# A change to a kernel

A Trainium2 kernel in Tile. Each change is traced through the code before it is run; then its result is given, and at the end why.

## The inputs

From the reference program:

~~~python
D_MODEL = 1024
BATCH = 1
SEQ = 512
DEPTH = 2
EPS = 1e-6
DA_HEADS = 8
DA_QK_DIM = 64
DA_V_DIM = 2 * DA_QK_DIM
DA_WIDTH = DA_HEADS * DA_V_DIM
Q_BLOCK = 128
ML_HEADS = 4
ML_QK_DIM = 128
ML_V_DIM = 256
ML_WIDTH = ML_HEADS * ML_V_DIM
ML_CHUNK = 128
CONV_WIDTH = 4
SG_GROUPS = 8
SG_CHUNK = 128
SG_WIDTH = 2 * D_MODEL
SG_GROUP_DIM = SG_WIDTH // SG_GROUPS
EVEN_SIZES = (
    DA_HEADS * 2 * DA_QK_DIM,
    DA_HEADS * 2 * DA_QK_DIM,
    DA_WIDTH,
    DA_WIDTH,
    2 * ML_HEADS * ML_QK_DIM,
    ML_WIDTH,
    ML_HEADS,
    ML_HEADS,
    ML_WIDTH,
    ML_WIDTH,
)
EVEN_IN = sum(EVEN_SIZES)
ODD_SIZES = (SG_WIDTH, SG_WIDTH, SG_WIDTH)
ODD_IN = sum(ODD_SIZES)
DEPTH_2 = 1
N_META = 16
CONV_WIDTH_2 = 3
D_CONV = D_MODEL
CONV_GROUPS = 16
SB_HEAD_DIM = 64
SB_HEADS = 16
D_ATTN = SB_HEADS * SB_HEAD_DIM
N_BRANCH = 2
D_IN = 3 * D_CONV + 3 * D_ATTN + N_BRANCH * D_MODEL
D_FF = 2816
RMS_EPS = 1e-6
_drawn_inputs = setup_inputs
def setup_inputs(seed=0):
    out = dict(first_inputs(seed))
    for name, value in second_inputs(seed + 1).items():
        if name != "x":
            out[name + "_2"] = value
    return out
def setup_inputs(seed=0):
    import zlib
    import numpy as np
    out = dict(_drawn_inputs(seed))
    spreads = {}
    factors = {'l0_b_igate': 64.0,
     'l0_conv_b': 3.16,
     'l0_lambda_q2': 5.565,
     'l0_lambda_k2': 27.493,
     'b_gate_2': 8.0,
     'l0_lambda_q1': 64.0,
     'l0_lambda_k1': 64.0}
    for name, (base, spread) in spreads.items():
        noise = np.random.default_rng([zlib.crc32(name.encode()), seed]).standard_normal(out[name].shape)
        drawn = base * np.exp(spread * noise) if base else spread * noise
        out[name] = __import__('jax').numpy.asarray(drawn.astype(out[name].dtype))
    for name, factor in factors.items():
        out[name] = (out[name] * factor).astype(out[name].dtype)
    return out
~~~

## The kernel

This version passes the check below. Parts that the changes do not touch are left out, as marked.

~~~python
import itertools
from contextlib import ExitStack
import concourse.bass as bass
import concourse.tile as tile
from concourse import mybir
from concourse._compat import with_exitstack
F32 = mybir.dt.float32
F32R = mybir.dt.float32r
BF16 = mybir.dt.bfloat16
AF = mybir.ActivationFunctionType
ALU = mybir.AluOpType
AX = mybir.AxisListType
PSUM = bass.MemoryType.PSUM
EPS = 1e-6
MARK = lambda n: None
NEG = -1.0e30
SET_LN_EXP = 6
SET_GELU = 11
SET_SIGMOID = 2
D = 1024
S = 512
KT = 8
META = 16
L2 = 528
Q0 = 12
NQ = 516
HQ = 258
FF = 2816
@with_exitstack
def kernel_body(ctx: ExitStack, tc: tile.TileContext, a, out):
    nc = tc.nc
    V, A, G, T = nc.vector, nc.scalar, nc.gpsimd, nc.tensor
    pp = ctx.enter_context(tc.tile_pool(name="pp", bufs=1, space=PSUM))
    dr = ctx.enter_context(tc.tile_pool(name="dr", bufs=1, space=bass.MemoryType.DRAM))
    const = ctx.enter_context(tc.tile_pool(name="const", bufs=1))
    xsp = ctx.enter_context(tc.tile_pool(name="xsp", bufs=18))
    wrp = ctx.enter_context(tc.tile_pool(name="wrp", bufs=3))
    wsp = ctx.enter_context(tc.tile_pool(name="wsp", bufs=3))
    nrm = ctx.enter_context(tc.tile_pool(name="nrm", bufs=1))
    def load_set(set_id):
        ins = mybir.InstLoadActFuncSet(
            name=nc.get_next_instruction_name(), act_func_set_id=set_id,
            engine=mybir.EngineType.Activation, ins=[], outs=[])
        tc.keep_in_program_order(A.add_instruction(ins))
    rings = {}
    def banks(**kinds):
        rings.clear()
        rings.update((kind, itertools.cycle(ids)) for kind, ids in kinds.items())
    def pst(kind, n=512, name="ps"):
        return pp.tile([128, n], F32, tag=f"b{next(rings[kind])}", name=name)
    banks(mm=(0, 1, 2), at=(3, 4, 5, 6, 7))
    def split(src, hi, lo):
        A.copy(hi, src)
        V.tensor_tensor(lo, src, hi.bitcast(F32), op=ALU.subtract)
    def split_scaled(src, sc, hi, lo):
        A.activation(hi, src, AF.Copy, scale=sc)
        V.scalar_tensor_tensor(lo, src, sc, hi.bitcast(F32), op0=ALU.mult, op1=ALU.subtract)
    def load_w(w, k0, nk, c0, ncol):
        raw = wrp.tile([128, nk, ncol], F32, tag="wraw", name="wraw")
        nc.sync.dma_start(raw, w[k0 * 128:(k0 + nk) * 128, c0:c0 + ncol].rearrange("(k p) c -> p k c", p=128))
        return raw
    def split_w(raw, pool=None, tag=""):
        pool = pool or wsp
        sh = list(raw.shape)
        hi = pool.tile(sh, F32R, tag="whi" + tag, name="whi")
        lo = pool.tile(sh, F32R, tag="wlo" + tag, name="wlo")
        split(raw, hi, lo)
        return hi, lo
    def mm3(ps, ah, al, bh, bl, first, last, **kw):
        T.matmul(ps, lhsT=ah, rhs=bh, start=first, stop=False, **kw)
        T.matmul(ps, lhsT=ah, rhs=bl, start=False, stop=False, **kw)
        T.matmul(ps, lhsT=al, rhs=bh, start=False, stop=last, **kw)
    def w_cols(w, c0, n):
        for c in range(c0, c0 + n, 128):
            yield split_w(load_w(w, 0, KT, c, 128))
    def proj(wt, xs, c0, n):
        ps = pst("mm", n)
        wh, wl = wt
        for k in range(KT):
            mm3(ps, wh[:, k, :], wl[:, k, :], xs[k][0][:, c0:c0 + n], xs[k][1][:, c0:c0 + n], k == 0, k == KT - 1)
        return ps
    def ctile(shape, dt=F32, name="c"):
        return const.tile(shape, dt, tag=name, name=name)
    MARK('init')
    load_set(SET_LN_EXP)
    ones = ctile([128, 128], name="ones")
    G.memset(ones, 1.0)
    ident = ctile([128, 128], name="ident")
    G.affine_select(ident, ones, pattern=[[1, 128]], compare_op=ALU.is_equal, fill=0.0, base=0, channel_multiplier=-1)
    identb = ctile([128, 128], BF16, name="identb")
    A.copy(identb, ident)
    epsc = ctile([128, 1], name="epsc")
    G.memset(epsc, EPS)
    def mask(name, n, base, cm, step, op, fill):
        m = ctile([128, n], BF16, name=name)
        f = new_acc()[:, :n]
        G.memset(f, 0.0)
        G.affine_select(f, f, pattern=[[step, n]], compare_op=op, fill=fill, base=base, channel_multiplier=cm)
        A.copy(m, f)
        return m
# ... lines 101 to 106 left out
    CUTS = (0, 42, 115, 213)
# ... lines 108 to 113 left out
    def load_params(rows, c0, n, eng):
        for nm, m in vecs:
            if c0 <= col0[nm] < c0 + n:
                src = a[nm]
                if len(src.shape) == 3:
                    src = src.rearrange("o k c -> (o k) c")
                src = src.rearrange("k (r c) -> (k r) c" if len(src.shape) == 2 else "(r c) -> r c", c=128)
                r = col0[nm] - c0
                eng.dma_start(rows[r:r + m, :], src)
    def put_params(rows, c0, n):
        ps = pst("at", 128, "ps_p")
        T.transpose(ps[:, :n], rows[:n, :], ident[:n, :n])
        V.tensor_copy(pcol[:, c0:c0 + n], ps[:, :n])
    def pv(name, i):
        c = col0[name] + i
        return pcol[:, c:c + 1]
    hd = dr.tile([KT, 128, L2], F32, name="hd")
    h = [None] * KT
    def new_h(pool):
        for i in range(KT):
            h[i] = pool.tile([128, L2], F32, tag=f"h{i}", name=f"h{i}")
    def load_h(pool, c0, n):
        new_h(pool)
        for i in range(KT):
            nc.sync.dma_start(h[i][:, c0:c0 + n], hd[i][:, c0:c0 + n])
    def save_h(i, c0, n):
        nc.sync.dma_start(hd[i][:, c0:c0 + n], h[i][:, c0:c0 + n])
    def new_xs():
        return (xsp.tile([128, L2], F32R, tag="xs", name="xh"), xsp.tile([128, L2], F32R, tag="xs", name="xl"))
    def square_into(acc, src, c, first, add):
        if first:
            A.activation(acc[:, c], src, AF.Square)
        else:
            tag = "sq" if add is V else "sp"
            sq = nrm.tile([128, 272], F32, tag=tag, name="sq", bufs=2)[:, :c.stop - c.start]
            A.activation(sq, src, AF.Square)
            add.tensor_tensor(acc[:, c], acc[:, c], sq, op=ALU.add)
    def make_xs(i, x_, gname, c0, c, acc):
        hs = h[i][:, c0 + c.start:c0 + c.stop]
        split_scaled(hs, pv(gname, i), x_[0][:, c], x_[1][:, c])
        square_into(acc, hs, c, i == 0, G)
    def rsqrt_rows(ps, dst, width):
        A.activation(dst, ps, AF.Ln, scale=1.0 / width, bias=epsc[:ps.shape[0], 0:1])
        A.activation(dst, dst, AF.Exp, scale=-0.5)
    def new_acc():
        return nrm.tile([128, L2], F32, tag="acc", name="acc", bufs=2)
    def stats_bc(acc, r, width, cuts, kind="at"):
        for c in cuts:
            ps = pst(kind, c.stop - c.start, "ps_st")
            T.matmul(ps, lhsT=ones, rhs=acc[:, c], start=True, stop=True)
            rsqrt_rows(ps, r[:, c], width)
    def stats_tok(acc, r, width, ts):
        ps = pst("at", 4, "ps_rt")
        for t in ts:
            T.matmul(ps[:, t:t + 1], lhsT=acc[:, t * 128:(t + 1) * 128], rhs=ones[:, 0:1], start=True, stop=True)
        c = slice(ts[0], ts[-1] + 1)
        rsqrt_rows(ps[:, c], r[:, c], width)
    def new_rb():
        return nrm.tile([128, L2], F32, tag="rbc", name="rbc", bufs=2)
    def new_rt():
        return nrm.tile([128, 4], F32, tag="rtok", name="rtok")
    def sigmoid_exp(d, pool, tag, bufs, n):
        s = pool.tile([128, n], F32, tag=tag, name="sg", bufs=bufs)
        V.tensor_scalar(s, d, -80.0, None, op0=ALU.max)
        A.activation(s, s, AF.Exp, scale=-1.0)
        A.activation(s, s, AF.Ln, bias=1.0)
        A.activation(s, s, AF.Exp, scale=-1.0)
        return s
    def evac_y(ps, yt, acc, i, c, gname):
        A.activation(yt[:, c], ps, AF.Copy, scale=pv(gname, i))
        for o in range(c.start, c.stop, 272):
            e = min(o + 272, c.stop)
            square_into(acc, ps[:, o - c.start:e - c.start], slice(o, e), i == 0, V)
    def post_norm(yo, acc, r, c, hc0, then):
        stats_bc(acc, r, D, [c], "pn")
        for i in range(KT):
            (G if i % 4 == 3 else V).tensor_tensor(yo[i][:, c], yo[i][:, c], r[:, c], op=ALU.mult)
            hs = h[i][:, hc0 + c.start:hc0 + c.stop]
            V.tensor_tensor(hs, hs, yo[i][:, c], op=ALU.add)
            then(i)
    HALVES = (slice(0, 256), slice(256, 512))
    def out_proj(w, y, new_y, hp, yo, acc, gname, groups, order, done, ahead=0):
        HOLD = 8
        end = len(groups) - 1
        state = [None] * len(groups)
        held = []
        def mms(gi, j, m, wh, wl, yh, yl, c):
            mc = slice(m * 128, (m + 1) * 128)
            mm3(state[gi][0][m][:, c], wh[:, mc], wl[:, mc], yh[:, c], yl[:, c], j == 0, j == 15,
                skip_group_check=gi == end)
        def step(gi, j):
            m0, ids = groups[gi]
            n = len(ids)
            if j == 0:
                state[gi] = [[pp.tile([128, S], F32, tag=f"b{b}", name="ps_o") for b in ids], None]
# ... lines 209 to 211 left out
            if keep or j % nk == 0:
                state[gi][1] = split_w(load_w(w, k, nk, m0 * 128, n * 128), hp if keep else None,
                                       f"{j}" if keep else "")
            wh, wl = (x_[:, 0 if keep else j % nk, :] for x_ in state[gi][1])
            if keep:
                yh, yl = hp.tile([128, S], F32R, tag=f"yh{j}", name="yh"), new_y(F32R)
# ... lines 218 to 240 left out
    m_qs = mask("m_qs", 128, 0, 1, -1, ALU.is_ge, NEG)
    nlam = ctile([128, 1], name="nlam")
    da_g = ctile([128, 1], name="da_g")
    gif = ctile([4, 2], name="gif")
    wif = nrm.tile([128, 272], F32, tag="sp", name="wif", bufs=2)[:, :KT * 8].rearrange("p (k c) -> p k c", k=KT)
    sp = tc.alloc_tile_pool(name="start", bufs=1)
    rb, rt = new_rb(), new_rt()
    prow = [sp.tile([128, 128], F32, tag=f"prow{i}", name=f"prow{i}") for i in range(2)]
    xt = [sp.tile([128, D], F32, tag=f"xt{t}", name=f"xt{t}") for t in range(4)]
# ... lines 250 to 260 left out
    ps = pst("at", 128, "ps_p")
    T.transpose(ps[:, :KT], prow[1][:KT, :], ident[:KT, :KT])
    V.tensor_copy(pg, ps[:, :KT])
    xs = [new_xs() for _ in range(KT)]
    ss = sp.tile([128, 4], F32, tag="ss", name="ss")
    hdt = hd.rearrange("k p c -> p k c")
    for t in range(4):
        c = slice(t * 128, (t + 1) * 128)
        sqx = sp.tile([128, D], F32, tag="sqx", name="sqx")
        A.activation(sqx, xt[t], AF.Square, accum_out=ss[:, t:t + 1])
        rsqrt_rows(ss[:, t:t + 1], rt[:, t:t + 1], D)
        hs = sp.tile([128, KT, 128], F32, tag="hs", name="hs", bufs=2)
        for j in range(2):
            ps = pst("at", S, "ps_x")
            for i in range(4):
                T.transpose(ps[:, i * 128:(i + 1) * 128], xt[t][:, (4 * j + i) * 128:(4 * j + i + 1) * 128], ident)
            for i in range(4):
                split_scaled(ps[:, i * 128:(i + 1) * 128], pg[:, 4 * j + i:4 * j + i + 1],
# ... lines 279 to 281 left out
    ps = pst("at", S, "ps_rb")
    for t in range(4):
        dg = sp.tile([128, 128], F32, tag="dg", name="dg", bufs=2)
        G.tensor_scalar(dg, ident, rt[:, t:t + 1], None, op0=ALU.mult)
        T.matmul(ps[:, t * 128:(t + 1) * 128], lhsT=ones, rhs=dg, start=True, stop=True)
    rb = rb[:, :S]
    A.copy(rb, ps)
    put_params(prow[0], 0, CUTS[1])
    sp.release()
    def tok_proj(w, c0, xs, raw=None):
        halves = [split_w(raw[k // 4] if raw else load_w(w, k, 4, c0, 256)) for k in (0, 4)]
        for t in range(4):
            ps = pst("mm", 256, "ps_v")
            for k in range(KT):
                wh, wl = halves[k // 4]
                c = slice(t * 128, (t + 1) * 128)
                mm3(ps, xs[k][0][:, c], xs[k][1][:, c], wh[:, k % 4, :], wl[:, k % 4, :], k == 0, k == KT - 1)
            yield t, ps
    w = a["l0_w_in"]
    with ExitStack() as l0:
        yp = l0.enter_context(tc.tile_pool(name="y0", bufs=16, reuse_waits="tile"))
        y = {}
        def new_y(dt=F32):
            return yp.tile([128, S], dt, tag="y", name="y")
        lp = tc.alloc_tile_pool(name="ml", bufs=1, reuse_waits="tile")
        def lt(tag, bufs=1, n=S, dt=F32, p=128, name=None):
            return lp.tile([p, n] if isinstance(n, int) else [p] + list(n), dt, tag=tag, name=name or tag, bufs=bufs)
        def v_proj(c0):
            vh = lt("vh", 2, (4, 256), F32R)
            vl = lt("vl", 2, (4, 256), F32R)
            for t, ps in tok_proj(w, c0, xs):
                split_scaled(ps, rt[:, t:t + 1], vh[:, t, :], vl[:, t, :])
            return vh, vl
        def silu_gate(ps):
            z = lt("t", 2)
            V.tensor_tensor(z, ps, rb, op=ALU.mult)
            sg = sigmoid_exp(z, lp, "sg", 3, S)
            G.tensor_tensor(sg, sg, z, op=ALU.mult)
            return sg
        MARK('ML')
        banks(mm=(0, 1), st=(2, 3), cs=(4,), nd=(5, 6), at=(7,))
# ... lines 323 to 325 left out
        G.affine_select(selc, selc, pattern=[[1, 4], [0, 128]], compare_op=ALU.is_equal, fill=0.0, base=0,
                        channel_multiplier=-1)
# ... lines 328 to 331 left out
        G.affine_select(mf, mf, pattern=[[0, 4], [1, 128]], compare_op=ALU.is_ge, fill=-NEG, base=0,
                        channel_multiplier=-1)
# ... lines 334 to 340 left out
        ps = pst("st", S, "ps_g")
        for k in range(KT):
            mm3(ps[:36], wifh[:, k, :], wifl[:, k, :], xs[k][0][:, :S], xs[k][1][:, :S], k == 0, k == KT - 1)
        gr = []
        for i in range(2):
            t_ = lt(("zs", "zg")[i], p=4)
            V.tensor_tensor(t_, ps[32 * i:32 * i + 4, :], rb[0:4, :], op=ALU.mult)
            V.tensor_scalar(t_, t_, gif[:, i:i + 1], None, op0=ALU.add)
            gr.append(t_)
        ig, fg = gr
        lf = lt("so", p=4)
        A.activation(lf, fg, AF.Abs)
        A.activation(lf, lf, AF.Exp, scale=-1.0)
        A.activation(lf, lf, AF.Ln, bias=1.0)
        V.scalar_tensor_tensor(lf, fg, 0.0, lf, op0=ALU.min, op1=ALU.subtract)
        em, mrow, iw = lt("nt", p=4), lt("st", p=4), lt("dm", p=4)
# ... lines 357 to 362 left out
        V.tensor_tensor(ig, ig, em, op=ALU.subtract)
        for c in range(4):
# ... lines 365 to 368 left out
            V.tensor_tensor(mpv[:, c + 1:c + 2], em[:, e:e + 1], mrow[:, e:e + 1], op=ALU.add)
            A.activation(iw[:, cs], mrow[:, cs], AF.Exp, scale=-1.0, bias=mpv[:, c:c + 1])
        mrh, mrl = lt("mrh", p=4, dt=F32R), lt("mrl", p=4, dt=F32R)
        split(mrow, mrh, mrl)
        V.tensor_tensor(em, em, mrow, op=ALU.add)
        V.tensor_scalar(em, em, -80.0, None, op0=ALU.max)
        A.activation(em, em, AF.Exp, scale=-1.0)
        ps = pst("at", 64, "ps_ac").rearrange("p (i a b) -> p i a b", i=4, a=4)
        for i, src in enumerate((ig, em, iw)):
            for c in range(4):
                T.transpose(ps[:, i, c, :], src[:, c * 128:(c + 1) * 128], ident[:4, :4])
        ends = iw.rearrange("p (c l) -> p c l", c=4)[:, :, 127]
        for hd_ in range(4):
            T.matmul(ps[:, 3, hd_, :], lhsT=selc[:, hd_, :], rhs=ends, start=True, stop=True)
        cols = lt("cols", n=(4, 4, 4))
        V.tensor_copy(cols, ps)
        acol, ecol, dec = (cols[:, i] for i in (0, 1, 3))
        icol = lt("icol", n=(4, 4))
        V.tensor_scalar(icol, cols[:, 2], 128.0 ** -0.5, None, op0=ALU.mult)
        VW = 258
        vbuf = [[lt(f"v{i}{p}", n=(4, VW), dt=F32R) for p in "hl"] for i in range(2)]
        for vh, vl in vbuf:
            for x_ in (vh, vl):
                G.memset(x_[:, :, 256:].bitcast(F32), 0.0)
            A.copy(vh[:, :, 256:257], ones[:, :4].rearrange("p (a b) -> p a b", a=4))
        def qk_proj(c0, ti, nm):
            ps = proj(next(w_cols(w, c0, 128)), xs, 0, S)
# ... lines 396 to 399 left out
            for tp in range(1, 4):
                V.scalar_tensor_tensor(cv[:, tp:], t_[:, :S - tp], pv("l0_conv_w", (3 - tp) * 8 + ti),
                                       cv[:, tp:], op0=ALU.mult, op1=ALU.add)
            sg = sigmoid_exp(cv, lp, "sg", 2, S)
            G.tensor_tensor(cv, cv, sg, op=ALU.mult)
            th, tl = lt(nm + "h", 2, dt=F32R), lt(nm + "l", 2, dt=F32R)
            split(cv, th, tl)
            return th, tl, cv
        def others():
            for c0, c1 in zip(CUTS[1:], CUTS[2:]):
                rows = new_acc()[:, :128]
                load_params(rows, c0, c1 - c0, nc.sync)
                put_params(rows, c0, c1 - c0)
            V.tensor_scalar(da_g, pv("l0_da_head_g", 0), 1.0 - (0.8 - 0.6), None, op0=ALU.mult)
            hm = new_rb()[:, :KT * META].rearrange("p (a b) -> p a b", a=KT)
            for j in range(2):
# ... lines 416 to 418 left out
                for i in range(4):
                    T.transpose(ps[:, i, :], mt[:, i * 128:(i + 1) * 128], ident[:META, :META])
                V.tensor_copy(hm[:, 4 * j:4 * j + 4, :], ps)
            nc.sync.dma_start(hdt[:, :, :META], hm)
# ... lines 423 to 427 left out
            V.tensor_reduce(lamr[:, 0:2], la[:, 256:384].rearrange("p (a b) -> p a b", a=2), op=ALU.add, axis=AX.X)
            A.activation(lamr[:, 0:2], lamr[:, 0:2], AF.Exp)
            V.tensor_tensor(lamr[:, 2:3], lamr[:, 0:1], lamr[:, 1:2], op=ALU.subtract)
            V.tensor_scalar(lamr[:, 3:4], lamr[:, 2:3], 0.8 - 0.6, -1.0, op0=ALU.add, op1=ALU.mult)
            ps = pst("at", 4, "ps_lam")
            T.matmul(ps[:, 0:1], lhsT=ones[0:1, :], rhs=lamr[:, 3:4], start=True, stop=True)
            V.tensor_copy(nlam, ps[:, 0:1])
        def sig_(e):
            A.activation(e, e, AF.Exp, scale=-1.0)
            A.activation(e, e, AF.Ln, bias=1.0)
            A.activation(e, e, AF.Exp, scale=-1.0)
        for hd_ in range(4):
            vh, vl = vbuf[hd_ % 2]
            for t, ps in tok_proj(w, 5120 + 256 * hd_, xs, None if hd_ else wv0):
                split_scaled(ps, rt[:, t:t + 1], vh[:, t, :256], vl[:, t, :256])
            qh, ql, _ = qk_proj(4096 + 128 * hd_, hd_, "q")
            kh, kl, kf = qk_proj(4608 + 128 * hd_, 4 + hd_, "k")
            ps = pst("st", S, "ps_bc")
            for i, src in enumerate((mrh, mrl)):
                T.matmul(ps, lhsT=sel[:, hd_, :], rhs=src, start=i == 0, stop=False)
            T.matmul(ps, lhsT=identb, rhs=m_st.rearrange("p a b -> p (a b)"), start=False, stop=True)
            dm = lt("dm", 1)
            for c in range(4):
                cs = slice(c * 128, (c + 1) * 128)
                A.activation(dm[:, cs], ps[:, cs], AF.Exp, scale=-1.0, bias=acol[:, c, hd_:hd_ + 1])
            ps = pst("st", S, "ps_st")
            for c in range(4):
                cs = slice(c * 128, (c + 1) * 128)
                mm3(ps[:, cs], kh[:, cs], kl[:, cs], qh[:, cs], ql[:, cs], True, True)
            st_ = lt("st", 1)
            V.scalar_tensor_tensor(st_, ps, 128.0 ** -0.5, dm, op0=ALU.mult, op1=ALU.mult)
# ... lines 459 to 461 left out
            for c in range(3):
                T.transpose(ps[:, c, :], kf[:, c * 128:(c + 1) * 128], ident)
            kwh, kwl = lt("kwh", n=(3, 128), dt=F32R), lt("kwl", n=(3, 128), dt=F32R)
            for c in range(3):
                split_scaled(ps[:, c, :], dm[:, c * 128 + 127:c * 128 + 128], kwh[:, c, :], kwl[:, c, :])
            nt = lt("nt", 1, (4, VW))
            cprev = None
            for c in range(4):
                cs = slice(c * 128, (c + 1) * 128)
                pi = pst("nd", VW, "ps_i")
                mm3(pi, sth[:, cs], stl[:, cs], vh[:, c, :], vl[:, c, :], True, True)
                A.copy(nt[:, c, :], pi)
                if c > 0:
                    px = pst("nd", VW, "ps_x")
                    mm3(px, qh[:, cs], ql[:, cs], ch, cl, True, True)
                    V.scalar_tensor_tensor(nt[:, c, :], px, icol[:, c, hd_:hd_ + 1], nt[:, c, :], op0=ALU.mult, op1=ALU.add)
                if c < 3:
                    pc = pst("cs", VW, "ps_c")
                    mm3(pc, kwh[:, c, :], kwl[:, c, :], vh[:, c, :], vl[:, c, :], True, True)
                    cf = lt("cf", 2, VW)
                    if c == 0:
                        V.tensor_copy(cf, pc)
                    else:
                        V.scalar_tensor_tensor(cf, cprev, dec[:, hd_, c:c + 1], pc, op0=ALU.mult, op1=ALU.add)
                    ch, cl = lt("ch", 2, VW, F32R), lt("cl", 2, VW, F32R)
                    split(cf, ch, cl)
                    cprev = cf
            rd = lt("rd", 2, (3, 4))
            den = nt[:, :, 256]
            V.tensor_scalar(rd[:, 0], den, -1.0, None, op0=ALU.mult)
            V.tensor_tensor(rd[:, 0], rd[:, 0], den, op=ALU.max)
            V.tensor_tensor(rd[:, 0], rd[:, 0], ecol[:, :, hd_], op=ALU.max)
            V.reciprocal(rd[:, 0], rd[:, 0])
            so = lt("so", 1, (4, 256))
            for t, ps in tok_proj(w, 6152 + 256 * hd_, xs):
                V.tensor_scalar(so[:, t, :], ps, rt[:, t:t + 1], -80.0, op0=ALU.mult, op1=ALU.max)
            sig_(so)
            for c in range(4):
                V.scalar_tensor_tensor(so[:, c, :], nt[:, c, :256], rd[:, 0, c:c + 1], so[:, c, :], op0=ALU.mult, op1=ALU.mult)
                A.activation(nt[:, c, :256], so[:, c, :], AF.Square, accum_out=rd[:, 1, c:c + 1])
            rsqrt_rows(rd[:, 1], rd[:, 1], 256)
            zs, zg = lt("zs", 1, (4, 256)), lt("zg", 1, (4, 256))
            for t, ps in tok_proj(w, 7176 + 256 * hd_, xs):
                V.tensor_scalar(zs[:, t, :], ps, rt[:, t:t + 1], None, op0=ALU.mult)
                V.tensor_scalar(zg[:, t, :], zs[:, t, :], -80.0, None, op0=ALU.max)
            sig_(zg)
            G.tensor_tensor(zs, zs, zg, op=ALU.mult)
            for c in range(4):
                V.scalar_tensor_tensor(so[:, c, :], so[:, c, :], rd[:, 1, c:c + 1], zs[:, c, :], op0=ALU.mult, op1=ALU.mult)
            for m in range(2):
                ps = pst("at", S, "ps_y")
                for c in range(4):
                    T.transpose(ps[:, c * 128:(c + 1) * 128], so[:, c, m * 128:(m + 1) * 128], ident)
                y[8 + 2 * hd_ + m] = new_y()
                A.activation(y[8 + 2 * hd_ + m], ps, AF.Copy, scale=pv("l0_ml_head_g", m))
            if hd_ == 1:
                others()
        MARK('DA')
        lp.release()
        lp = tc.alloc_tile_pool(name="da", bufs=1, reuse_waits="tile")
        banks(mm=(0, 1), po=(2,), sc=(3, 4, 5), pt=(6, 7))
        streams = {nm: w_cols(w, base, D) for nm, base in (("q", 0), ("k", 1024), ("z", 3072))}
        for hd_ in range(8):
            j = hd_ % 2
            qk = {}
            for nm in "qk":
                ps = proj(next(streams[nm]), xs, 0, S)
                t_ = lt("t", 2)
                V.tensor_tensor(t_, ps, rb, op=ALU.mult)
                th, tl = lt(nm + "h", 2, dt=F32R), lt(nm + "l", 2, dt=F32R)
                split_scaled(t_, 0.125 if nm == "q" else 1.0, th, tl)
                qk[nm] = th, tl
            if j == 0:
                vh, vl = v_proj(2048 + 128 * hd_)
            qh, ql = qk["q"]
            kh, kl = qk["k"]
            po = pst("po", S, "ps_oT")
            for qb in range(4):
                n = (qb + 1) * 128
                qs = slice(qb * 128, n)
                sm = lt("sm", 8, 6)
                es = []
                for c in range(2):
                    pr = slice(64 * c, 64 * c + 64)
                    ps = pst("sc", S, "ps_s")
                    mm3(ps[:, :n], qh[pr, qs], ql[pr, qs], kh[pr, :n], kl[pr, :n], True, False)
                    T.matmul(ps[:, qs], lhsT=identb, rhs=m_qs, start=False, stop=True)
                    V.tensor_reduce(sm[:, c:c + 1], ps[:, :n], op=ALU.max, axis=AX.X, negate=True)
                    e = lt(("cv", "dm")[c], 3)
                    A.activation(e[:, :n], ps[:, :n], AF.Exp, bias=sm[:, c:c + 1], accum_out=sm[:, 2 + c:3 + c])
                    es.append(e)
                V.reciprocal(sm[:, 4:6], sm[:, 2:4])
                dg = lt("dg", 3, 128)
                G.tensor_scalar(dg, ident, sm[:, 4:5], None, op0=ALU.mult)
                V.tensor_scalar(sm[:, 5:6], sm[:, 5:6], sm[:, 2:3], nlam, op0=ALU.mult, op1=ALU.mult)
                V.scalar_tensor_tensor(es[0][:, :n], es[1][:, :n], sm[:, 5:6], es[0][:, :n],
                                       op0=ALU.mult, op1=ALU.add)
                pt = pst("pt", S, "ps_aT")
                for s in range(qb + 1):
                    ss = slice(s * 128, (s + 1) * 128)
                    T.matmul(pt[:, ss], lhsT=es[0][:, ss], rhs=dg, start=True, stop=True)
                ah, al = lt("sth", 3, dt=F32R), lt("stl", 3, dt=F32R)
                split(pt[:, :n], ah[:, :n], al[:, :n])
                for s in range(qb + 1):
                    vc = slice(128 * j, 128 * j + 128)
                    ss = slice(s * 128, (s + 1) * 128)
                    mm3(po[:, qs], vh[:, s, vc], vl[:, s, vc], ah[:, ss], al[:, ss], s == 0, s == qb)
            o_ = y[hd_] = new_y()
            V.tensor_copy(o_, po)
            sq = lt("sq", 2)
            A.activation(sq, o_, AF.Square)
            ps = pst("pt", S, "ps_n")
            T.matmul(ps, lhsT=ones, rhs=sq, start=True, stop=True)
            rsqrt_rows(ps, sq, 128)
            V.scalar_tensor_tensor(o_, o_, da_g, sq, op0=ALU.mult, op1=ALU.mult)
            sg = silu_gate(proj(next(streams["z"]), xs, 0, S))
            V.tensor_tensor(o_, o_, sg, op=ALU.mult)
        lp.release()
        MARK('L0out')
        with tc.tile_pool(name="h1", bufs=1, reuse_waits="tile") as hp:
            load_h(hp, META, S)
            yo = [hp.tile([128, S], F32, tag=f"yo{i}", name=f"yo{i}") for i in range(KT)]
            acc, acc2 = new_acc(), new_acc()
            rn, rb, rt = new_rb(), new_rb(), new_rt()
            xs = []
            def done(c):
                if not xs:
                    xs.extend(new_xs() for _ in range(KT))
                banks(at=(0,), pn=(1,))
                post_norm(yo, acc, rn, c, META, lambda i: make_xs(i, xs[i], "l1_pre_g", META, c, acc2))
                for i in range(KT):
                    save_h(i, META + c.start, c.stop - c.start)
                stats_bc(acc2, rb, D, [c])
                stats_tok(acc2, rt, D, range(c.start // 128, c.stop // 128))
            out_proj(a["l0_w_out"], y, new_y, hp, yo, acc, "l0_post_g", ((0, (0, 1)), (2, (2, 3)), (4, (4, 5, 6, 7))),
                     [*range(8, 16), *range(8)], done, 12)
    MARK('L1')
    w = a["l1_w_in"]
    rb = rb[:, :S]
    banks(mm=(2, 3, 4, 5, 6, 7), at=(0, 1))
    load_set(SET_GELU)
    with ExitStack() as l1:
        yp = l1.enter_context(tc.tile_pool(name="y1", bufs=16))
        y = {}
        def new_y(dt=F32):
            return yp.tile([128, S], dt, tag="y", name="y")
        with tc.tile_pool(name="l1", bufs=1) as lp:
            def lt(tag, bufs=1, n=S, dt=F32, p=128, name=None):
                return lp.tile([p, n] if isinstance(n, int) else [p] + list(n), dt, tag=tag, name=name or tag, bufs=bufs)
            gv = [lt(f"gv{g}", 1, (4, 256)) for g in range(8)]
            ssq = lt("ssq", 1, (4, 8))
            for g in range(8):
                for t, ps in tok_proj(w, 2048 + 256 * g, xs):
                    A.activation(gv[g][:, t, :], ps, AF.Gelu_apprx_tanh, scale=rt[:, t:t + 1])
                    sqd = lt("sqd", 2, 256)
                    A.activation(sqd, gv[g][:, t, :], AF.Square, accum_out=ssq[:, t, g:g + 1])
            triu = lt("triu", 1, 128)
            G.affine_select(triu, ones, pattern=[[1, 128]], compare_op=ALU.is_ge, fill=0.0, base=0, channel_multiplier=-1)
            brow = lt("brow", 1, 1024, p=1)
            G.dma_start(brow, a["l1_b_spatial"].rearrange("(o g) t -> o (g t)", o=1))
            bsp = lt("bsp", 1, (8, 128))
            for i in range(2):
                ps = pst("at", S, "ps_b")
                T.matmul(ps, lhsT=ones[0:1, :], rhs=brow[:, i * 512:(i + 1) * 512], start=True, stop=True)
                A.copy(bsp[:, i * 4:(i + 1) * 4, :].rearrange("p a b -> p (a b)"), ps)
            rv = lt("rv", 1, 4)
            V.tensor_reduce(rv, ssq, op=ALU.add, axis=AX.X)
            load_set(SET_LN_EXP)
            rsqrt_rows(rv, rv, 2048)
            load_set(SET_GELU)
            MARK('L1b')
            banks(mm=(2, 3, 4), at=(0, 1, 5, 6, 7))
            for g in range(8):
                wsr = lt("wsr", 2, 128)
                G.dma_start(wsr, a["l1_w_spatial"][g])
                ps = pst("at", 128, "ps_ws")
                T.transpose(ps, wsr, ident)
                wm = lt("wm", 2, 128)
                V.tensor_tensor(wm, ps, triu, op=ALU.mult)
# ... lines 641 to 645 left out
                for m in range(2):
                    ps = pst("at", S, "ps_vs").rearrange("p (a b) -> p a b", a=4)
                    vh, vl = lt("vh", 2, (4, 128), F32R), lt("vl", 2, (4, 128), F32R)
                    for t in range(4):
                        vc = slice(m * 128, (m + 1) * 128)
                        split_scaled(gv[g][:, t, vc], rv[:, t:t + 1], vh[:, t, :], vl[:, t, :])
                        mm3(ps[:, t, :], vh[:, t, :], vl[:, t, :], wmh, wml, True, True)
                    t_ = lt("vs", 4, (4, 128))
                    V.scalar_tensor_tensor(t_, ps, pv("l1_sg_norm_g", 2 * g + m),
# ... lines 655 to 662 left out
                for m in range(2):
                    ps = proj(next(zw), xs, 0, S)
                    z, th = lt("z", 2), lt("th", 2)
                    V.tensor_tensor(z, ps, rb, op=ALU.mult)
                    A.activation(th, z, AF.Tanh, scale=0.5)
                    V.scalar_tensor_tensor(th, th, 1.0, z, op0=ALU.add, op1=ALU.mult)
                    y[2 * g + m] = new_y()
                    V.scalar_tensor_tensor(y[2 * g + m], th, 0.5, vs[m], op0=ALU.mult, op1=ALU.mult)
        MARK('L1out')
        load_set(SET_LN_EXP)
        with tc.tile_pool(name="h2", bufs=1, reuse_waits="tile") as hp:
            load_h(hp, 0, L2)
            yo = [hp.tile([128, S], F32, tag=f"yo{i}", name=f"yo{i}") for i in range(KT)]
# ... lines 676 to 678 left out
            def done(c):
                if not xs:
                    xs.extend(new_xs() for _ in range(KT))
                banks(at=(0,), pn=(1,))
                c2 = slice(c.start + META if c.start else 0, c.stop + META)
                post_norm(yo, acc, rn, c, META, lambda i: make_xs(i, xs[i], "g_pre_mix_2", 0, c2, acc2))
                for i in range(KT):
                    save_h(i, c2.start, c2.stop - c2.start)
                stats_bc(acc2, rb, D, [c2])
            out_proj(a["l1_w_out"], y, new_y, hp, yo, acc, "l1_post_g", ((0, (0, 1, 5, 6)), (4, (2, 3, 4, 7))), range(16), done)
    w = a["w_in_2"][0]
    with ExitStack() as b2:
        my = b2.enter_context(tc.tile_pool(name="my", bufs=1, reuse_waits="tile"))
        banks(mm=(2, 3, 4, 5, 6, 7), at=(0, 1))
        def proj2(wt, xs, c0, hn):
            return [proj(wt, xs, c0, hn), proj(wt, xs, c0 + hn, hn)]
        def evac_r(pss, c0, hn, dst):
            for i, ps in enumerate(pss):
                V.tensor_tensor(dst[:, i * hn:(i + 1) * hn], ps, rb[:, c0 + i * hn:c0 + (i + 1) * hn], op=ALU.mult)
        def tt(tag, bufs):
            return my.tile([128, L2], F32, tag=tag, name=tag, bufs=bufs)
        MARK('MXatt')
        def ring(tag, dt=F32):
            return my.tile([128, NQ], dt, tag=tag, name=tag, bufs=KT)
        of, yc = [], []
        mx = tc.alloc_tile_pool(name="mxa", bufs=1, reuse_waits="tile")
        def mt_(tag, bufs=1, n=S, dt=F32, p=128):
            return mx.tile([p, n] if isinstance(n, int) else [p] + list(n), dt, tag=tag, name=tag, bufs=bufs)
        MR = 48
# ... lines 708 to 719 left out
        ps = pst("at", 1, "ps_rm")
        T.matmul(ps[:MR, :], lhsT=accm, rhs=ones[:, 0:1], start=True, stop=True)
        rtm = mt_("rtm", 1, 1)
        rsqrt_rows(ps[:MR, :], rtm[:MR, :], D)
        tri = mt_("tri", 1, 128, F32R)
        triq = mt_("triq", 1, MR, F32R, MR)
# ... lines 726 to 746 left out
        G.affine_select(fq, fq, pattern=[[0, 2], [1, 4]], compare_op=ALU.is_gt, fill=NEG, base=Q0,
                        channel_multiplier=-1)
# ... lines 749 to 756 left out
        def values(g):
            ws = [split_w(load_w(w, k, 4, 5120 + 256 * g, 256)) for k in (0, 4)]
            for t in range(5):
                ps = pst("mm", 256, "ps_v")
                mr = 128 if t < 4 else MR
                for k in range(KT):
# ... lines 763 to 766 left out
                    else:
                        xh, xl = (x_[:, k, :] for x_ in xsm)
                    mm3(ps[:mr], xh, xl, wh[:, k % 4, :], wl[:, k % 4, :], k == 0, k == KT - 1)
                if t < 4:
                    for j in range(2):
                        vh, vl = (x_[:, t, 0::2, :] for x_ in vbuf[(2 * g + j) % 3])
                        split_scaled(ps[:, 128 * j:128 * j + 128].rearrange("p (b d) -> p b d", b=2),
                                     rt[:, t:t + 1], vh, vl)
                else:
                    for hh in range(2):
                        r = slice(32 * hh, 32 * hh + META)
                        vh, vl = (x_[r, :].rearrange("p (a b d) -> p a b d", a=2, b=2)[:, :, hh, :]
                                  for x_ in vm[g % 2])
                        split_scaled(ps[r, :].rearrange("p (a b d) -> p a b d", a=2, b=2)[:, :, hh, :],
                                     rtm[r, :], vh, vl)
        kw = dict(skip_group_check=True)
        def soft(ps, p=128, n=S):
            V.tensor_scalar(ps, ps, 80.0, None, op0=ALU.min)
            e = mt_("e", 4)[:p, :n]
            A.activation(e, ps, AF.Exp)
            A.activation(e, e, AF.Ln, bias=1.0)
            eh, el = mt_("eh", 4, S, F32R)[:p, :n], mt_("el", 4, S, F32R)[:p, :n]
            V.tensor_copy(eh, e)
            V.tensor_tensor(el, e, eh.bitcast(F32), op=ALU.subtract)
            return e, eh, el
        def weights(ps, p=128, n=S):
            a_ = mt_("aw", 1)[:p, :n]
            A.activation(a_, ps, AF.Exp)
            ah, al = mt_("ah", 2, S, F32R)[:p, :n], mt_("al", 2, S, F32R)[:p, :n]
            split(a_, ah, al)
            return ah, al
        def minus(ps, m_, sp, c0, n):
            for x_ in sp:
                T.matmul(ps, lhsT=m_, rhs=x_[:, c0:c0 + n], start=False, stop=False, **kw)
        kw_, qw_, bw, cw, hw = (w_cols(w, o, D) for o in (4096, 3072, 0, 1024, 2048))
        two = []
        for m in range(KT):
# ... lines 804 to 813 left out
            if m == 0:
                banks(mm=(2, 3, 4), zm=(0,), z2=(1,), po=(5,), ab=(6, 7))
            vh, vl = vbuf[m % 3]
            for x_, y_ in zip(km[m % 4], (kh, kl)):
                for hh in range(2):
# ... lines 819 to 822 left out
            def scores(ps, hh, b, start):
                pr = slice(64 * hh, 64 * hh + 64)
                ks = slice(META + 128 * b, META + 128 * b + 128)
                qs = slice(4 + 128 * b, NQ)
                if hh == 1 and b == 2:
                    mm3(ps, *k2[m % 2], qh[:, qs], ql[:, qs], start, False, **kw)
                else:
                    mm3(ps, kh[pr, ks], kl[pr, ks], qh[pr, qs], ql[pr, qs], start, False, **kw)
                T.matmul(ps[:, :128], lhsT=identb, rhs=m_st, start=False, stop=True, **kw)
            ms = slice(128 * (m % 2), 128 * (m % 2) + 128)
            vmh, vml = (x_[:, ms] for x_ in vm[m // 2 % 2])
            pm = pst("zm", S, "ps_zm")
            mm3(pm[:MR], *km[m % 4], qh[:, 4:], ql[:, 4:], True, True, **kw)
            pc = pst("z2", S, "ps_z2")
            scores(pc[:, :256], 0, 2, True)
# ... lines 838 to 841 left out
            po_first = [True]
            po = None
            def pv_(n0, a_, c0, hh, b):
                for l_, r_ in ((vh, 0), (vh, 1), (vl, 0)):
                    T.matmul(po[:, n0:], lhsT=l_[:, b, hh:hh + 2, :].rearrange("p a d -> p (a d)"), rhs=a_[r_][:, c0:c0 + S - n0], start=po_first[0],
                             stop=False, **kw)
                    po_first[0] = False
            for hh in range(2):
# ... lines 850 to 874 left out
                ab = weights(ps)
                if po is None:
                    po = pst("po", S, "ps_o")
                pv_(384, ab, 384, hh, 3)
                pv_(128, ab, 0, hh, 1)
# ... lines 880 to 884 left out
            am = weights(pm[:MR], MR)
            mm3(po, vmh, vml, *am, False, True, **kw)
            of.append(ring("of"))
            A.copy(of[m][:, 4:], po)
            two.append((*km[m % 4], qh[:, :4], ql[:, :4], vmh, vml))
            if m % 2:
                pm = pst("zm", 8, "ps_zq")
                for j, t_ in enumerate(two):
                    mm3(pm[:MR, 4 * j:4 * j + 4], *t_[:4], j == 0, False, **kw)
                T.matmul(pm[:MR], lhsT=identb[:MR, :MR], rhs=m_qm.rearrange("p a b -> p (a b)"), start=False,
                         stop=True, **kw)
                _, emh, eml = soft(pm[:MR], MR, 8)
                minus(pm[:MR], triq, (emh, eml), 0, 8)
                ah, al = weights(pm[:MR], MR, 8)
                pq = pst("po", 8, "ps_oq")
                for j, t_ in enumerate(two):
                    c = slice(4 * j, 4 * j + 4)
                    mm3(pq[:, c], *t_[4:], ah[:, c], al[:, c], True, True)
                    A.copy(of[m - 1 + j][:, :4], pq[:, c])
                two = []
# ... lines 905 to 908 left out
            G.tensor_tensor(cc, cc, hc, op=ALU.mult)
            V.tensor_scalar(hc, cc, pv("conv_w_mix_2", 16 + m), None, op0=ALU.mult)
            for tp in (1, 2):
                V.scalar_tensor_tensor(hc[:, tp:], cc[:, :NQ - tp], pv("conv_w_mix_2", (2 - tp) * 8 + m), hc[:, tp:],
# ... lines 913 to 918 left out
        mx = tc.alloc_tile_pool(name="mx", bufs=1, reuse_waits="tile")
        part = [mx.tile([128, NQ], F32, tag=f"part{i}", name=f"part{i}") for i in range(KT)]
        def split_into(tag, src, spare=False):
            for i, x_ in enumerate(src):
                hi = mx.tile([128, NQ], F32R, tag="hi", name="hi", bufs=16)
                if spare and i == 0:
                    lo = mx.tile([128, NQ], F32R, tag="spare" + tag, name="lo")
                else:
                    lo = ring(tag, F32R)
                split(x_, hi, lo)
                yield hi, lo
        ot, yc = list(split_into("of", of, True)), list(split_into("yc", yc, True))
        def gated(gate_c0, bi, wp, src, emit):
            gw = w_cols(w, gate_c0, D)
            pw = w_cols(wp, 0, D)
            for m in range(KT):
                gt = tt("t1", 2)[:, :NQ]
                evac_r(proj2(next(gw), xs, Q0, HQ), Q0, HQ, gt)
                A.activation(gt, gt, AF.Sigmoid, bias=pv("b_gate_2", bi * 8 + m))
                emit(m, proj2(next(pw), src, 0, HQ), gt)
        def emit_attn(m, pss, sg):
            for i, ps in enumerate(pss):
                V.tensor_tensor(part[m][:, i * HQ:(i + 1) * HQ], ps, sg[:, i * HQ:(i + 1) * HQ], op=ALU.mult)
        def emit_conv(m, pss, sg):
            for i, ps in enumerate(pss):
                s_ = slice(i * HQ, (i + 1) * HQ)
                V.tensor_tensor(sg[:, s_], ps, sg[:, s_], op=ALU.mult)
            G.tensor_tensor(part[m], part[m], sg, op=ALU.add)
        load_set(SET_SIGMOID)
        MARK('MXpa')
# ... lines 949 to 953 left out
        mo = tc.alloc_tile_pool(name="mo", bufs=1, reuse_waits="tile")
        mg = list(split_into("of", part))
        yo = [mx.tile([128, NQ], F32, tag=f"part{i}", name=f"yo{i}") for i in range(KT)]
# ... lines 957 to 963 left out
        HM = 5
# ... lines 965 to 986 left out
    with ExitStack() as ff:
        fp = ff.enter_context(tc.tile_pool(name="fp", bufs=2))
        act = [fp.tile([128, S], F32, tag=f"act{i}", name=f"act{i}", bufs=1) for i in range(22)]
        gpb = fp.tile([128, D], F32, tag="gpb", name="gpb", bufs=1)
        wu = a["w_up_gate_2"][0]
        uw, gw = w_cols(wu, 0, FF), w_cols(wu, FF, FF)
        for m in range(22):
            wt = next(uw)
            u = fp.tile([128, NQ], F32, tag="u", name="u")
# ... lines 996 to 998 left out
            cv = fp.tile([128, S], F32, tag="cv", name="cv")
            V.tensor_scalar(cv, u[:, 4:], pv("conv_w_ffn_2", 44 + m), None, op0=ALU.mult)
            for tp in (1, 2):
                V.scalar_tensor_tensor(cv, u[:, 4 - tp:NQ - tp], pv("conv_w_ffn_2", (2 - tp) * 22 + m), cv,
# ... lines 1003 to 1009 left out
        ht = [fp.tile([128, D], F32, tag=f"ht{t}", name=f"ht{t}", bufs=1) for t in range(4)]
        for i in range(KT):
            hl = fp.tile([128, S], F32, tag="hl", name="hl")
            G.dma_start(hl, hd[i][:, META:])
            ps = pst("at", S, "ps_h")
            for t in range(4):
                T.transpose(ps[:, t * 128:(t + 1) * 128], hl[:, t * 128:(t + 1) * 128], ident)
            for t in range(4):
                V.tensor_copy(ht[t][:, i * 128:(i + 1) * 128], ps[:, t * 128:(t + 1) * 128])
        for i in range(2):
            grow = fp.tile([128, S], F32, tag="u", name="grow")
            G.dma_start(grow[0:1, :S], a["g_post_ffn_2"][:, i * 512:(i + 1) * 512])
            ps = pst("at", S, "ps_gb")
            T.matmul(ps, lhsT=ones[0:1, :], rhs=grow[0:1, :S], start=True, stop=True)
            A.copy(gpb[:, i * 512:(i + 1) * 512], ps)
        MARK('FFdn')
        load_set(SET_LN_EXP)
        wd = a["w_down_2"][0]
        pss = [[pp.tile([128, S], F32, tag=f"b{(2 + 2 * t + i) % 8}", name="ps_d") for i in range(2)] for t in range(4)]
        def down(k, t, ah, al, wh, wl):
            for i in range(2):
                cs = slice(i * 512, (i + 1) * 512)
                mm3(pss[t][i], ah[:, t * 128:(t + 1) * 128], al[:, t * 128:(t + 1) * 128], wh[:, cs], wl[:, cs],
                    k == 0, k == 21)
# ... lines 1034 to 1044 left out
        for t in range(4):
            for k, *ops in held:
                down(k, t, *ops)
            sq = fp.tile([128, S], F32, tag="sqd", name="sq")
            ss = fp.tile([128, 3], F32, tag="ss", name="ss")
# ... lines 1050 to 1053 left out
            for i in range(2):
                cs = slice(i * 512, (i + 1) * 512)
                o_ = fp.tile([128, S], F32, tag="u", name="o_")
# ... lines 1057 to 1059 left out
_INS = [
# ... lines 1061 to 1066 left out
def kernel(**inputs):
# ... lines 1068 to 1072 left out
    for name in _INS:
        arr = _np.ascontiguousarray(inputs[name])
        arrays[f"in_{name}_dram"] = arr
        aps[name] = nc.dram_tensor(f"in_{name}_dram", arr.shape, mybir.dt.from_np(arr.dtype), kind="ExternalInput").ap()
    out = nc.dram_tensor("out_0_dram", (1, S, D), F32, kind="ExternalOutput").ap()
# ... lines 1078 to 1082 left out
~~~

## The check

Each version is built for the chip and then run in the instruction-level simulator with its race detector on. The run must end, and the outputs must be finite and agree with the reference within bounds. A version can fail by a data race, a semaphore race, a deadlock, NaN or inf, wrong values, a read of memory that it has not written, or a refusal by the build. The simulator fills memory that was never written with NaN and refuses most reads of bytes that still belong to an earlier tile. Tile gives a tile its slot at its first write; tiles of one tag take their slots in the order in which the code first writes them, while other ready work may be reordered; a deadlock over slots is found when the kernel is built.

## Change 1, to the kernel above

~~~diff
--- before.py
+++ after.py
@@ -536,10 +536,12 @@
             qh, ql = qk["q"]
             kh, kl = qk["k"]
             po = pst("po", S, "ps_oT")
+            ls = lt("ls", 2, (5, 4))
+            sq, on = lt("sq", 2, 128), lt("on", 2)
             for qb in range(4):
                 n = (qb + 1) * 128
                 qs = slice(qb * 128, n)
-                sm = lt("sm", 8, 6)
+                sm = lt("sm", 8, 4)
                 es = []
                 for c in range(2):
                     pr = slice(64 * c, 64 * c + 64)
@@ -548,34 +550,36 @@
                     T.matmul(ps[:, qs], lhsT=identb, rhs=m_qs, start=False, stop=True)
                     V.tensor_reduce(sm[:, c:c + 1], ps[:, :n], op=ALU.max, axis=AX.X, negate=True)
                     e = lt(("cv", "dm")[c], 3)
-                    A.activation(e[:, :n], ps[:, :n], AF.Exp, bias=sm[:, c:c + 1], accum_out=sm[:, 2 + c:3 + c])
+                    A.activation(e[:, :n], ps[:, :n], AF.Exp, bias=sm[:, c:c + 1], accum_out=ls[:, c, qb:qb + 1])
                     es.append(e)
-                V.reciprocal(sm[:, 4:6], sm[:, 2:4])
-                dg = lt("dg", 3, 128)
-                G.tensor_scalar(dg, ident, sm[:, 4:5], None, op0=ALU.mult)
-                V.tensor_scalar(sm[:, 5:6], sm[:, 5:6], sm[:, 2:3], nlam, op0=ALU.mult, op1=ALU.mult)
-                V.scalar_tensor_tensor(es[0][:, :n], es[1][:, :n], sm[:, 5:6], es[0][:, :n],
+                V.reciprocal(sm[:, 2:3], ls[:, 1, qb:qb + 1])
+                V.tensor_scalar(sm[:, 3:4], sm[:, 2:3], ls[:, 0, qb:qb + 1], nlam, op0=ALU.mult, op1=ALU.mult)
+                V.scalar_tensor_tensor(es[0][:, :n], es[1][:, :n], sm[:, 3:4], es[0][:, :n],
                                        op0=ALU.mult, op1=ALU.add)
                 pt = pst("pt", S, "ps_aT")
                 for s in range(qb + 1):
                     ss = slice(s * 128, (s + 1) * 128)
-                    T.matmul(pt[:, ss], lhsT=es[0][:, ss], rhs=dg, start=True, stop=True)
+                    T.transpose(pt[:, ss], es[0][:, ss], ident)
                 ah, al = lt("sth", 3, dt=F32R), lt("stl", 3, dt=F32R)
                 split(pt[:, :n], ah[:, :n], al[:, :n])
                 for s in range(qb + 1):
                     vc = slice(128 * j, 128 * j + 128)
                     ss = slice(s * 128, (s + 1) * 128)
-                    mm3(po[:, qs], vh[:, s, vc], vl[:, s, vc], ah[:, ss], al[:, ss], s == 0, s == qb)
-            o_ = y[hd_] = new_y()
-            V.tensor_copy(o_, po)
-            sq = lt("sq", 2)
-            A.activation(sq, o_, AF.Square)
-            ps = pst("pt", S, "ps_n")
-            T.matmul(ps, lhsT=ones, rhs=sq, start=True, stop=True)
-            rsqrt_rows(ps, sq, 128)
-            V.scalar_tensor_tensor(o_, o_, da_g, sq, op0=ALU.mult, op1=ALU.mult)
+                    mm3(po[:, qs], ah[:, ss], al[:, ss], vh[:, s, vc], vl[:, s, vc], s == 0, s == qb)
+                V.reciprocal(ls[:, 2, qb:qb + 1], ls[:, 0, qb:qb + 1])
+                A.activation(sq, po[:, qs], AF.Square, scale=ls[:, 2, qb:qb + 1], accum_out=ls[:, 3, qb:qb + 1])
+            rsqrt_rows(ls[:, 3], ls[:, 4], 128)
+            V.tensor_tensor(ls[:, 4], ls[:, 4], ls[:, 2], op=ALU.mult)
+            for qb in range(4):
+                qs = slice(qb * 128, (qb + 1) * 128)
+                V.tensor_scalar(on[:, qs], po[:, qs], ls[:, 4, qb:qb + 1], None, op0=ALU.mult)
             sg = silu_gate(proj(next(streams["z"]), xs, 0, S))
-            V.tensor_tensor(o_, o_, sg, op=ALU.mult)
+            ps = pst("pt", S, "ps_yT")
+            for qb in range(4):
+                qs = slice(qb * 128, (qb + 1) * 128)
+                T.transpose(ps[:, qs], on[:, qs], ident)
+            y[hd_] = new_y()
+            V.scalar_tensor_tensor(y[hd_], ps, da_g, sg, op0=ALU.mult, op1=ALU.mult)
         lp.release()
         MARK('L0out')
         with tc.tile_pool(name="h1", bufs=1, reuse_waits="tile") as hp:
~~~

### Trace

1. Hunks in diff order.
 - `ls = lt("ls", 2, (5, 4))`: new tag, [128,5,4] F32, two slots per partition of 80 bytes each.
 - `sq, on = lt("sq", 2, 128), lt("on", 2)`: tag `sq` narrows from 512 to 128 columns and `on` is new at 512 columns.
 - `sm` goes from 6 to 4 columns.
 - The Exp row sums go to `ls[:, c, qb:qb+1]` instead of `sm[:, 2 + c:3 + c]`.
 - Reciprocal, ratio and combine now use `sm[:, 2:3]` and `sm[:, 3:4]`; `dg` and its GpSimd scaling go.
 - `T.transpose(pt[:, ss], es[0][:, ss], ident)` replaces a matmul with `dg` (banks 6, 7).
 - The `mm3` into `po` (bank 2) swaps its operands.
 - New per-block reciprocal and Square with accumulation; a [128,4] rsqrt; per-block scaling into `on`; four transposes into `ps_yT` (tag from `pt`); one final multiply into `y[hd_]`.
 - The `tensor_copy` of `po`, the `ones` matmul `ps_n` and the old normalising multiplies go.

2. Orientation of `po`. `es[0][:, ss]` has 128 queries on partitions and 128 keys in columns. Its transpose puts keys on partitions, so `ah[:, ss]` is [keys, queries]. As `lhsT` against `vh[:, s, vc]`, [keys, 128 value dims], the product is [queries, value dims]. For qb=0 only s=0 runs, into columns 0:128. For qb=2, s=0,1,2 accumulate into 256:384, and for qb=3, s=0..3 into 384:512. Both operands are F32R with contiguous inner runs, the same pairing that `tok_proj` makes of `xs` and `wh`. Shapes agree.

3. Does the missing 1/l0 come back exactly once? Call the two sums l0 and l1. `V.reciprocal(sm[:, 2:3], ls[:, 1, qb:qb + 1])` gives 1/l1. The `tensor_scalar` multiplies by l0 and by `nlam`, so the combine gives e0 + e1·nlam·l0/l1. That is l0 times the intended weights. `ls[:, 2]` holds 1/l0, used as the Square's `scale`, so `ls[:, 3]` receives the sum of squares of the normalised output. `rsqrt_rows(ls[:, 3], ls[:, 4], 128)` therefore applies epsilon at the same scale as before. Then `ls[:, 4]` is multiplied by `ls[:, 2]`, and `on` = `po`·rsqrt/l0. One factor of 1/l0 remains in the result, as required.

4. Axis of the norm. The old code summed over partitions with `ones`, where value dims lay. Now value dims are in columns, and `accum_out` sums along the free dimension over `po[:, qs]`, which is exactly 128 dims of one head for 128 queries. The per-query scalar `ls[:, 4, qb:qb + 1]` is a [128,1] column on the query partitions. The gain `da_g` is per value dim; it is applied only after the transposes into `ps_yT`, where value dims are on partitions again, and `sg` is in that layout too because `proj` gives output channels on partitions. The final `y[hd_]` is [value dim, 512 tokens], as `out_proj` received it before.

5. Is every byte of `ls` written before its read? Row 0 and row 1, column qb, are written by the Exp activations for c=0 and c=1. Row 2 comes from the second reciprocal and row 3 from the Square. After qb=3 all four columns of rows 2 and 3 exist, and only then does `rsqrt_rows` read row 3 whole. Row 4 is written by the Ln, rewritten in place by the Exp, and then scaled. `sm` columns 0 and 1 come from the reductions, 2 and 3 from the new lines. `on` is filled by four blocks before the transposes read it. No read of unwritten bytes is left.

6. PSUM accumulation in `po`. At qb=1, s=0 the matmul has `start=True`, which clears the bits of the whole of bank 2. Could this spoil columns 0:128? The Trainium skill states that the flag clears bits over the bank and leaves data untouched, and that only later non-first matmuls onto those columns would overwrite. Block 0 receives no more matmuls. The groups are not interleaved: s=qb carries the stop before the next begins. Data of blocks 0 to 2 survives for the later `on` reads.

7. Could a bank conflict occur, with ScalarE squaring `po[:, 0:128]` while TensorE writes 128:256? Both touch bank 2, and the skill calls that a collision even on disjoint columns. The two accesses belong to one Tile tensor, and Tile serialises same-bank accesses of two engines within a tensor. The same holds for the VectorE reads into `on` against the last Square: `on` also depends through `ls[:, 4]` on every Square, so those are ordered twice. `ps_yT` is written only by TensorE before the one VectorE read.

8. Removed waits. The old chain held `po` until `tensor_copy(o_, po)`; now it is held until the last `tensor_scalar` into `on`. The next head's `po` takes tag b2 and waits for that release. No line of that last reader needs a tile of the next head. The `pt` ring still gives five tiles per head: four `ps_aT` and then `ps_yT` in place of `ps_n`. `ps_yT` needs `on`, which needs `po`, which needs the four earlier `pt` tiles; all come earlier in code order. `y[hd_]` takes its slot once per head, in order, out of sixteen. `ls`, `sq` and `on` have two slots each and are freed by their own head. No cycle appears.

9. `sq` is one tile written four times and read by nobody. All four writes are on ScalarE, a strict FIFO engine, and Tile tracks the write-after-write. Discarding it is the pattern of `sqx`. No fault.

10. Operand legality. The Square takes a PSUM input, a [128,1] SBUF scale and an accumulator output; the Gelu call with `scale=rt[:, t:t + 1]` shows such a scale. Square and Ln/Exp run under the set already loaded. The two pointer scalars of `V.tensor_scalar(sm[:, 3:4], ...)` are both F32. `scalar_tensor_tensor(y[hd_], ps, da_g, sg, ...)` has one PSUM tensor, within the rule of at most one for VectorE. All operands start at partition 0. Both new transposes have F32 input, F32 output and an F32 `ident`, and fill 128×128. GpSimd touches no PSUM in the new lines.

11. Space in pool `da`: `sq` loses 3072 bytes, `dg` loses 1536, `on` adds 4096 and `ls` adds 160 before padding. The net is a decrease of several hundred bytes before rounding, so space is no issue.

12. Ranges. e0 is at most 1 and l0 lies between 1 and 512, since the row maximum contributes 1. Deferring the division by l0 scales by at most 512, and the split hi/lo keeps relative accuracy. `da_g` and `nlam` are written in `others()`, partly left out, but the printed lines set both before `MARK('DA')`.

13. Weighing. No fault was found. The riskiest new access is ScalarE's repeated read of bank 2 between accumulation groups of `po`; Tile's same-bank serialising orders it, and `s == 0, s == qb` closes each group before the read. The algebra of step 3 and layout of step 4 preserve the result. The forecast is that the version passes.

Verdict before the run: it passes the check (chance of passing: 94 in 100).

### Result

The version passed the check.

## Why change 1 passed

A near version read memory that it had not written, or went out of bounds:

~~~text
RuntimeError: Attempt to read data for sbuf tensor ls_3072 (id: 326) accessed memory that's potentially conflicting with
  - v0l_411 (line 308, id: 75)
~~~

From that version to this one:

~~~diff
--- before.py
+++ after.py
@@ -569,5 +569,5 @@
                 V.reciprocal(ls[:, 2, qb:qb + 1], ls[:, 0, qb:qb + 1])
                 A.activation(sq, po[:, qs], AF.Square, scale=ls[:, 2, qb:qb + 1], accum_out=ls[:, 3, qb:qb + 1])
-            rsqrt_rows(ls[:, 4], ls[:, 3], 128)
+            rsqrt_rows(ls[:, 3], ls[:, 4], 128)
             V.tensor_tensor(ls[:, 4], ls[:, 4], ls[:, 2], op=ALU.mult)
             for qb in range(4):
~~~

`rsqrt_rows(ps, dst, width)` runs `A.activation(dst, ps, AF.Ln, ...)` and then `A.activation(dst, dst, AF.Exp, scale=-0.5)`: the first argument is read, the second written. `ls` has five rows. The Exp sums write rows 0 and 1, the reciprocal row 2, and the Square's `accum_out` row 3. Row 4 has no writer before this call. With `rsqrt_rows(ls[:, 3], ls[:, 4], 128)` the Ln reads the finished sums and creates row 4, which `V.tensor_tensor(ls[:, 4], ls[:, 4], ls[:, 2], op=ALU.mult)` then scales.

The near version differs only in swapping these arguments, so its Ln reads row 4 unwritten. The message names `ls_3072` against `v0l_411`. The latter is a `vbuf` tile of pool `ml`, released at `MARK('DA')` before pool `da` opens, so `ls` likely lies on its old bytes. The message does not name the reading instruction; the Ln is the first reader of row 4, hence likely the one refused.

The rule is that for most reads, this Ln's among them, each byte of a tile must be written under that tile before it is read. It comes from the check's description and the message; the argument order comes from the code.

On a chip. No chip run of this version is shown, and a pass in the simulator leaves that open.

The trace in hindsight. Step 5 decided it: row 3 is written by the four Squares before the call, and row 4 is "written by the Ln, rewritten in place by the Exp". The recount of step 11 gives, before padding, 3072 + 1536 bytes freed against 4096 + 160 added, net 352 less. Step 12 draws on `others`, partly left out, but the lines writing `da_g` and `nlam` are printed. Step 13 put the greatest risk on bank 2, while the near version broke on the rows of `ls`, which step 5 had closed. The pass settles, for the simulator, the doubts over bank 2, the slots and the values.

To carry over. When a change moves results into rows of a new scratch tile and calls a helper with two rows of it, read the helper's signature for which argument is the source, and check that this row already has a writer.
